# A change to a kernel

A Trainium2 kernel in raw Bass. Each change is traced through the code before it is run; then its result is given, and at the end why.

## The inputs

From the reference program:

~~~python
D_MODEL = 1024
BATCH = 1
SEQ = 1024
DEPTH = 2
HG_WIDTH = D_MODEL // 2
HG_DK = 128
HG_HEADS = HG_WIDTH // HG_DK
HG_CHUNK = 64
RW_WIDTH = D_MODEL // 2
RW_HEAD = 64
RW_HEADS = RW_WIDTH // RW_HEAD
RW_DECAY_RANK = 64
RW_ICL_RANK = 64
RW_VRES_RANK = 32
N_BRANCH = 2
HG_COLS = 4 * HG_WIDTH
RW_COLS = 4 * RW_WIDTH + RW_DECAY_RANK + RW_ICL_RANK
GATE_COLS = N_BRANCH * D_MODEL
N_IN = HG_COLS + RW_COLS + GATE_COLS
DN_ALPHA = (2 * DEPTH) ** 0.25
DN_BETA = (8 * DEPTH) ** -0.25
LN_EPS = 1e-5
RMS_EPS = 1e-6
GN_EPS = 64e-5
L2_EPS = 1e-12
LB_FLOOR = 1e-30
DEPTH_2 = 1
GRID_W = 64
CTX_LEN = 256
N_HEADS = 8
N_KV_HEADS = 2
HEAD_DIM = 64
KV_GROUP = N_HEADS // N_KV_HEADS
ATTN_WIDTH = N_HEADS * HEAD_DIM
KV_WIDTH = N_KV_HEADS * HEAD_DIM
WINDOW = 128
BLOCK = 128
ROPE_THETA = 10000.0
POOL_WINDOWS = (2, 4, 8, 16)
N_POOL_GROUPS = 4
POOL_WIDTH = D_MODEL - ATTN_WIDTH
POOL_GROUP_DIM = POOL_WIDTH // N_POOL_GROUPS
MIX_WIDTH = ATTN_WIDTH + POOL_WIDTH
N_EXPERTS = 64
def setup_inputs(seed=0):
    out = dict(first_inputs(seed))
    for name, value in second_inputs(seed + 1).items():
        if name != "x":
            out[name + "_2"] = value
    return out
def setup_inputs(seed=0):
    import zlib
    import numpy as np
    out = dict(_drawn_inputs(seed))
    spreads = {}
    factors = {'b_ada': 4.076,
     'hg_norm_g': 24.736,
     'rw_w_up': 8.0,
     'rw_a0': 5.136,
     'rw_a_up': 4.553,
     'rw_k_k': 22.843,
     'rw_k_a': 5.826,
     'rw_v0': 6.39,
     'rw_v_down': 7.797,
     'rw_v_up': 6.493,
     'rw_gn_g': 29.306,
     'rw_gn_b': 27.688,
     'attn_sink_2': 64.0}
    for name, (base, spread) in spreads.items():
        noise = np.random.default_rng([zlib.crc32(name.encode()), seed]).standard_normal(out[name].shape)
        drawn = base * np.exp(spread * noise) if base else spread * noise
        out[name] = __import__('jax').numpy.asarray(drawn.astype(out[name].dtype))
    for name, factor in factors.items():
        out[name] = (out[name] * factor).astype(out[name].dtype)
    return out
~~~

## The kernel

This version passes the check below. Parts that the changes do not touch are left out, as marked.

~~~python
import itertools
from contextlib import ExitStack
import numpy as np
import concourse.bass as bass
from concourse import mybir
F32 = mybir.dt.float32
F32R = mybir.dt.float32r
I32 = mybir.dt.int32
ALU = mybir.AluOpType
ACT = mybir.ActivationFunctionType
AX = mybir.AxisListType.X
P = 128
T = 1024
HALF = 512
D = 1024
KT = D // P
# ... lines 17 to 31 left out
def wait(eng, sem, value, unit=1):
    if isinstance(value, int):
        if value > 0:
            eng.wait_ge(sem, value)
        return
    value = eng.snap(value)
    if unit:
        eng.wait_ge(sem, unit)
    eng.wait_ge(sem, value)
# ... lines 41 to 52 left out
        self.eng, self.sem, self.base, self.n = eng, sem, 0, 0
# ... lines 54 to 64 left out
class Kernel:
    def __init__(self, nc, I, out, ctx, scratch):
        self.nc, self.I, self.out, self.ctx = nc, I, out, ctx
# ... lines 68 to 79 left out
        self.hG = nc.alloc_sbuf_tensor_at("gate_h", [P, 2, KT, HALF], F32R, offset=at_xT)
# ... lines 81 to 85 left out
        self.ps = ctx.enter_context(nc.psum_tensor("ps", [P, 8, HALF], F32))
        self.keep = keep
    def second_block(self):
# ... lines 89 to 91 left out
        self.gu0 = [self.nc.alloc_sbuf_tensor_at(f"exp_gu{u}", [P, KT, 2 * DE], F32, offset=at)
                    for u, at in enumerate((self.at_xT, self.at_mix, self.at_mix + 4 * T * 4))]
        self.wd0 = [self.nc.alloc_sbuf_tensor_at(f"exp_wd{u}", [P, 2, D], F32, offset=self.at_xT + (4 + 2 * u) * T * 4) for u in range(2)]
# ... lines 95 to 109 left out
    def sb(self, name, shape, dt=F32):
        return self.ctx.enter_context(self.k.nc.sbuf_tensor(f"s_{self.name}_{name}", shape, dt))
    def sem(self, name):
        self.sems.append(self.k.nc.alloc_semaphore(f"{self.name}_{name}"))
        return self.sems[-1]
    def block(self):
        return self.ctx.enter_context(self.k.nc.Block())
def modulation(k):
    nc, I = k.nc, k.I
# ... lines 119 to 121 left out
    with Stage(k, "ada") as s:
# ... lines 123 to 127 left out
        tiles_ready, row_ready, turned, tiles_taken, own = (s.sem(n) for n in "tiles_ready row_ready turned tiles_taken own".split())
# ... lines 129 to 193 left out
TERMS = ((0, 0), (0, 1), (1, 0))
# ... lines 195 to 199 left out
def projection(k, l):
    nc, I = k.nc, k.I
# ... lines 202 to 206 left out
    with Stage(k, f"proj{l}") as s:
# ... lines 208 to 215 left out
        hi_ready, lo_ready, half_ready = s.sem("hi_ready"), s.sem("lo_ready"), s.sem("half_ready")
# ... lines 217 to 243 left out
        def _(sp):
# ... lines 245 to 253 left out
            for i, b, cur, old in steps(sp, unrolled=True):
                n = i * NB + b
                wait(sp, lo_ready, n - NB + 1)
# ... lines 257 to 262 left out
                if 0 <= t < KT:
# ... lines 264 to 267 left out
                    sp.dma_start(k.scratch["hs"][:, y, t, :], hS[:, y, t, HALF:T].bitcast(F32)).then_inc(st_h, 16)
# ... lines 269 to 272 left out
                if KT <= t and n < KEEP + 3 * KT:
                    x = n - KEEP - 2 * KT
                    for y in range(2):
                        sp.dma_start(k.hG[:, y, x, :].bitcast(F32), hS[:, y, x, 0:HALF].bitcast(F32)).then_inc(st_g, 16)
# ... lines 277 to 279 left out
        def _(pool):
            for t in range(0, KT, 2):
                pool.wait_ge(hhi_ready, t + 1)
                pool.tensor_tensor(hS[:, 1, t], o[:, t % NB], hS[:, 0, t], ALU.subtract).then_inc(hlo_p, 1)
            for i, b, cur, old in steps(pool):
                wait(pool, hi_ready, i * NB + (b + 1))
                pool.tensor_tensor(wS[:, b, 1], w[:, b], wS[:, b, 0], ALU.subtract).then_inc(lo_ready, 1)
        @block.vector
        def _(dve):
# ... lines 289 to 291 left out
            def low(t):
                dve.wait_ge(hhi_ready, t + 1)
                dve.tensor_tensor(hS[:, 1, t], o[:, t % NB], hS[:, 0, t], ALU.subtract).then_inc(hlo_v, 1)
            for t in range(KT):
# ... lines 296 to 300 left out
                if t % 2 == 0 and t:
                    low(t - 1)
            low(KT - 1)
            for i, b, cur, old in steps(dve):
# ... lines 305 to 310 left out
                dve.tensor_copy(o[:, b, HALF:T], k.ps[:, 2 * b + 1, :]).then_inc(taken_v, 1)
# ... lines 312 to 336 left out
        def _(act):
            def high(i, b):
# ... lines 339 to 341 left out
                act.activation(wS[:, b, 0], w[:, b], ACT.Copy).then_inc(hi_ready, 1)
# ... lines 343 to 347 left out
            for i, b, cur, old in steps(act):
# ... lines 349 to 355 left out
                act.activation(o[:, b, 0:HALF], k.ps[:, 2 * b, :], ACT.Copy).then_inc(taken_a, 1)
# ... lines 357 to 362 left out
        def _(pe):
            for i, b, cur, old in steps(pe):
# ... lines 365 to 377 left out
                wait(pe, hi_ready, n + 1)
                wait(pe, lo_ready, n + 1)
# ... lines 380 to 382 left out
                for half in range(2):
                    for t in range(KT):
                        if isinstance(n, int) and n == 0 and half == 0:
# ... lines 386 to 388 left out
                        for x, y in TERMS:
                            mm = pe.matmul(k.ps[:, 6 + half if last else 2 * b + half, :], wS[:, b, x, t, :],
                                           hS[:, y, t, half * HALF:(half + 1) * HALF],
                                           start=(t == 0 and x + y == 0), stop=(t == KT - 1 and x == 1))
                    mm.then_inc(half_ready, 1)
class Gates:
    def __init__(self, k, l, s, first, count, place, banks, early=0, ahead=0):
        self.k, self.l, self.first, self.count, self.banks = k, l, first, count, banks
        self.early, self.split = early, count + ahead
        self.raw, self.w, self.before = k.wraw[place], k.wG[place], k.wG[1 - place]
        self.out = s.sb("og", [P, HALF])
        self.loaded = [s.sem("slab_loaded0"), s.sem("slab_loaded1")]
        self.split_high, self.split_low, self.done, self.taken, self.kept = (
            s.sem("slab_" + n) for n in ("high", "low", "done", "taken", "kept"))
    def part(self, g):
        u, y = (self.first + g) // 2, (self.first + g) % 2
        return u // NGATE, u % NGATE, y * (KT // 2)
    def weights(self, sp, g):
        if self.early <= g < self.split:
            n = g - self.early
            half, slab, t0 = self.part(g)
            wait(sp, self.split_low, n - 1)
            sp.dma_start(self.raw[:, n % 2], self.k.I["w_in"][self.l, CG1 + slab, :, t0:t0 + KT // 2, :]).then_inc(self.loaded[n % 2], 16)
    def high(self, act, g):
        if self.early <= g < self.split:
# ... lines 414 to 418 left out
    def low(self, pool, g):
        if self.early <= g < self.split:
            n = g - self.early
            pool.wait_ge(self.split_high, n + 1)
            pool.tensor_tensor(self.w[:, n % RING, 1], self.raw[:, n % 2], self.w[:, n % RING, 0], ALU.subtract).then_inc(self.split_low, 1)
    def piece(self, pe, g):
        if g < self.count:
            half, slab, t0 = self.part(g)
# ... lines 427 to 429 left out
            weight = self.w[:, n % RING] if n >= 0 else self.before[:, (self.first + g) % RING]
            if t0 == 0:
                wait(pe, self.taken, max([u + 1 for u in range(g // 2) if self.banks[u] == self.banks[g // 2]], default=0))
            for t in range(t0, t0 + KT // 2):
                for w, h in TERMS:
# ... lines 435 to 442 left out
    def keep(self, sp, u):
        if 2 * u < self.count:
            half, slab, t0 = self.part(2 * u)
            sp.wait_ge(self.taken, u + 1)
            sp.dma_start(self.k.scratch["gates"][half, slab % KT, :, slab // KT, :], self.out[:]).then_inc(self.kept, 16)
# ... lines 448 to 453 left out
def hgrn(k, l):
    nc, I = k.nc, k.I
# ... lines 456 to 459 left out
    with Stage(k, f"hg{l}") as s:
# ... lines 461 to 465 left out
        S = s.sb("S", [P, 2, NC, P])
# ... lines 467 to 479 left out
        sg_ready, kf_ready, qp_ready, sc_ready, sc_taken, far_taken, upd_ready, vt_ready, vt_taken, kt_ready, kt_taken, kv_ready = (
            [s.sem(f"{n}{e}") for e in range(2)] for n in
            "sg_ready kf_ready qp_ready sc_ready sc_taken far_taken upd_ready vt_ready vt_taken kt_ready kt_taken kv_ready".split())
        ld_par, ld_mask, own, own_a, small, lb_exp, st_y, ln_ready = (s.sem(n) for n in "ld_par ld_mask own own_a small lb_exp st_y ln_ready".split())
        fill = Gates(k, l, s, 0, IN_HGRN, 1, [6 + u % 2 for u in range(IN_HGRN // 2)], ahead=RING)
        near_taken, acc_ready, S_ready, o_ready, sq_ready, ms_ready, rstd_ready, ez_ready, po_taken, head_done = (
            s.sem(n) for n in "near_taken acc_ready S_ready o_ready sq_ready ms_ready rstd_ready ez_ready po_taken head_done".split())
# ... lines 487 to 541 left out
        def _(pool):
            for g in range(fill.split):
                fill.low(pool, g)
        @block.scalar
        def _(act):
            mine = Steps(act, own_a)
            def gates(h):
# ... lines 549 to 551 left out
                act.activation(F[:, e], F[:, e], ACT.Sigmoid).then_inc(sg_ready[e], 1)
# ... lines 553 to 655 left out
        def _(dve):
            mine = Steps(dve, own)
            def bounds():
                dve.wait_ge(ld_par, 16)
                mine.do(dve.tensor_tensor(tmp[:, :, 2:3], par[:, :, 0:1], par[:, :, 1:2], ALU.max))
                for c in range(2):
                    dve.tensor_tensor(tmp[:, :, c:c + 1], par[:, :, c:c + 1], tmp[:, :, 2:3], ALU.subtract).then_inc(small, 1)
# ... lines 663 to 670 left out
                mine.do(dve.tensor_tensor(tmp[:, :, 3:4], tmp[:, :, 3:4], tmp[:, :, 0:1], ALU.subtract))
                mine.mark(dve.tensor_scalar(par[:, :, REST:REST + 1], tmp[:, :, 3:4], -1.0, 1.0, ALU.mult, ALU.add))
                mine.do(dve.tensor_scalar(par[:, :, LOW:LOW + 1], tmp[:, :, 3:4], LB_FLOOR, None, ALU.max))
            def decays(h):
                e = h % 2
                dve.wait_ge(sg_ready[e], h // 2 + 1)
# ... lines 677 to 770 left out
        def _(pe):
# ... lines 772 to 845 left out
            def sums(h):
# ... lines 847 to 853 left out
                for a in range(2):
                    mm = pe.matmul((pv, pv, late, last)[h][:, a * HALF:(a + 1) * HALF], k.ones[:], t2[:, e, a * HALF:(a + 1) * HALF],
# ... lines 856 to 898 left out
def rwkv(k, l):
    nc, I = k.nc, k.I
# ... lines 901 to 908 left out
    with Stage(k, f"rw{l}") as s:
# ... lines 910 to 927 left out
        S = s.sb("S", [P, NCK, C])
# ... lines 929 to 950 left out
        def h2(ap, i):
            return ap[:, i * HALF:(i + 1) * HALF]
# ... lines 953 to 962 left out
        names = ("ld_mask ld_par ld_low ld_r ld_k ld_v ld_z ld_lora ld_vf st_v own own_a low_par low_in low_tanh pair_done ld_pm turn_m part_k part_r part_v part_z "
# ... lines 964 to 966 left out
                 "ft_taken w_ready w_taken rq_ready rq_taken yl_ready yl_taken sc_psum S_ready y_ready y_taken mu_ready ysq_in ysq_ready var_ready ln_ready rstd_ready "
                 "st_y ld_y ld_x ld_h0 ld_h1").split()
        sm = {n: s.sem(n) for n in names}
        (ld_mask, ld_par, ld_low, ld_r, ld_k, ld_v, ld_z, ld_lora, ld_vf, st_v, own, own_a, low_par, low_in, low_tanh, pair_done, ld_pm, turn_m, part_k, part_r,
# ... lines 971 to 974 left out
         y_ready, y_taken, mu_ready, ysq_in, ysq_ready, var_ready, ln_ready, rstd_ready, st_y, ld_y, ld_x, ld_h0, ld_h1) = (sm[n] for n in names)
# ... lines 976 to 978 left out
        def _(sp):
# ... lines 980 to 993 left out
            def first_values(q):
                if l:
                    wait(sp, pair_done, q - 1)
# ... lines 997 to 1052 left out
        def _(pool):
# ... lines 1054 to 1056 left out
            def last(p):
                pool.wait_ge(last_done, p + 1)
                pool.wait_ge(gate_done, p + 1)
                pool.tensor_tensor(k.yrw[:, p, :], t2[:], z[:], ALU.mult).then_inc(pair_done, 1)
# ... lines 1061 to 1067 left out
            for g in range(8):
                fill.low(pool, g)
            key_rate(0)
            fill.low(pool, 8)
            decayed_k(0)
            for g in range(9, IN_START + 2):
                fill.low(pool, g)
            for p in range(PAIRS):
                more = p + 1 < PAIRS
                g = IN_START + p * IN_PAIR
                fill.low(pool, g + 2)
                fill.low(pool, g + 3)
                if p:
                    last(p - 1)
                for x in range(4, 9):
                    fill.low(pool, g + x)
                gate(p)
                fill.low(pool, g + 9)
# ... lines 1086 to 1090 left out
        def _(act):
# ... lines 1092 to 1108 left out
            def gate_part(p):
                act.wait_ge(ld_z, 16 * (p + 1))
                wait(act, pair_done, p)
# ... lines 1112 to 1157 left out
            def identities(p):
                wait(act, y_taken, p)
# ... lines 1160 to 1284 left out
        def _(dve):
# ... lines 1286 to 1301 left out
            def mix(q, x):
                if l and x == 0:
                    dve.wait_ge(ld_vf, 16 * (q + 1))
                    dve.wait_ge(shift_v, q + 1)
                    dve.tensor_tensor(vf[:], vf[:], v[:], ALU.subtract).then_inc(vsub, 1)
# ... lines 1307 to 1430 left out
            for p in range(PAIRS):
# ... lines 1432 to 1515 left out
                dve.tensor_tensor(t2[:].rearrange("p (c h n) -> p h c n", h=2, n=C),
                                  banks(k, 2).rearrange("p (c h n) -> p h c n", h=2, n=C),
                                  Yl.rearrange("p (h c n) -> p h c n", h=2, n=C), ALU.add).then_inc(y_taken, 1)
                dve.wait_ge(y_taken, p + 1)
# ... lines 1520 to 1524 left out
        def _(pe):
# ... lines 1526 to 1564 left out
            def means(p, i):
                if i == 0:
                    pe.wait_ge(y_taken, p + 1)
# ... lines 1568 to 1667 left out
            for p in range(PAIRS):
# ... lines 1669 to 1671 left out
                wait(pe, y_taken, p)
# ... lines 1673 to 1823 left out
def merge(k, l):
    nc, I = k.nc, k.I
    NJ = D // P
    NM = 2 * NJ
    with Stage(k, f"mix{l}") as s:
        mS = s.sb("mS", [P, 2, KT, HALF], F32R)
        gate, lnp = s.sb("gate", [P, KT]), s.sb("lnp", [P, 2, KT])
        yS = s.sb("yS", [P, 2, KT, HALF], F32R)
        w, wS = s.sb("w", [P, 2, KT, P]), s.sb("wS", [P, 2, 2, KT, P], F32R)
        sg, tmp = s.sb("sg", [P, 2, 2, HALF]), s.sb("tmp", [P, HALF])
        t = s.sb("t", [P, 2, HALF])
        sq, rstd = s.sb("sq", [P, KT, HALF]), s.sb("rstd", [P, HALF])
# ... lines 1836 to 1838 left out
        (gate_ready, hi_ready, lo_ready, slab_done, ys_ready, sg_ready, m_ready, mul_done, high_ready, low_ready, t_ready, x_ready,
         mean_ready, xc_ready, sq_ready, var_ready, own_a, rstd_ready, own) = (s.sem(n) for n in (
             "gate_ready hi_ready lo_ready slab_done ys_ready sg_ready m_ready mul_done high_ready low_ready t_ready x_ready "
             "mean_ready xc_ready sq_ready var_ready own_a rstd_ready own").split())
# ... lines 1843 to 1851 left out
        def cut(hf):
            return slice(hf * HALF, (hf + 1) * HALF)
        @block.sync
        def _(sp):
            def slab(z):
                hf, out, j, b = z // (2 * NJ), z // NJ % 2, z % NJ, z % 2
                wait(sp, lo_ready, z - 1)
# ... lines 1859 to 1883 left out
        def _(pool):
            for z in range(4 * NJ):
                pool.wait_ge(hi_ready, z + 1)
                pool.tensor_tensor(wS[:, z % 2, 1], w[:, z % 2], wS[:, z % 2, 0], ALU.subtract).then_inc(lo_ready, 1)
        @block.scalar
        def _(act):
            mine = Steps(act, own_a)
            def gates(m):
                b = m % 2
                act.wait_ge(ld_sg[b], 16 * (m // 2 + 1))
                act.activation(sg[:, b], sg[:, b], ACT.Sigmoid).then_inc(sg_ready, 1)
            def high(z):
                if z < 4 * NJ:
# ... lines 1897 to 1899 left out
                    act.activation(wS[:, z % 2, 0], w[:, z % 2], ACT.Copy).then_inc(hi_ready, 1)
# ... lines 1901 to 1912 left out
            def deviation(hf):
                act.wait_ge(var_ready, hf + 1)
                mine.do(act.activation(rstd[:], k.ps[:, 6, :], ACT.Ln, scale=1.0 / D, bias=LN_EPS))
# ... lines 1916 to 1937 left out
        def _(dve):
# ... lines 1939 to 1941 left out
            def merged(m):
                hf, j, b = m // NJ, m % NJ, m % 2
                dve.wait_ge(sg_ready, m + 1)
# ... lines 1945 to 1954 left out
                dve.tensor_tensor(mS[:, 1, j], tmp[:], mS[:, 0, j], ALU.subtract).then_inc(low_ready, 1)
            def inputs(hf, x):
                dve.wait_ge(yh_ready, hf * KT + x + 1)
                dve.tensor_tensor(yS[:, 1, x], k.mix[:, x, cut(hf)], yS[:, 0, x], ALU.subtract).then_inc(yl_ready, 1)
# ... lines 1959 to 1962 left out
            def centre(hf):
                dve.wait_ge(mean_ready, hf + 1)
                dve.wait_ge(x_ready, (hf + 1) * NJ)
                for j in range(KT):
                    dve.scalar_tensor_tensor(k.xT[:, j, cut(hf)], k.ps[:, 7, :], -1.0 / D, k.xT[:, j, cut(hf)], ALU.mult, ALU.add)\
# ... lines 1968 to 1996 left out
        def _(pe):
            def branches(m):
                hf, j, b = m // NJ, m % NJ, m % 2
                z = at(hf, j, 0)
                pe.wait_ge(hi_ready, z + 1)
                pe.wait_ge(lo_ready, z + 1)
                wait(pe, m_ready, 2 * (m - 1))
                for x in range(KT):
                    if j == 0:
                        pe.wait_ge(yl_ready, hf * KT + x + 1)
                    for u, v in TERMS:
# ... lines 2008 to 2012 left out
            def product(q):
                z, b = at(q // NJ, q % NJ, 1), q % 2
                pe.wait_ge(hi_ready, z + 1)
                pe.wait_ge(lo_ready, z + 1)
                wait(pe, t_ready, q - 1)
                for x in range(KT):
                    if q % NJ == 0:
                        pe.wait_ge(low_ready, q + x + 1)
                    for u, v in TERMS:
# ... lines 2022 to 2056 left out
PAD = 8
C2 = 2 * NADA1
def rms_modulated(k, name, jobs, loads=(), needs=(), sums=None):
    nc, I = k.nc, k.I
    with Stage(k, name) as s:
# ... lines 2062 to 2064 left out
        ld, sq_ready, ss_ready, own_a, rstd_ready, own, scaled, done = (
            s.sem(n) for n in "ld sq_ready ss_ready own_a rstd_ready own scaled done".split())
# ... lines 2067 to 2073 left out
        def _(act):
# ... lines 2075 to 2080 left out
            for i, (src, dst, N, g, c, v) in enumerate(jobs):
                wait(act, ss_ready, i + 1 if sums is None else 0)
                ss = banks(k, 2 * i if sums is None else sums)[:, 0:N]
                mine.do(act.activation(rstd[:, i, 0:N], ss, ACT.Ln, scale=1.0 / D, bias=EPS))
# ... lines 2085 to 2089 left out
        def _(pe):
            for i, (src, dst, N, g, c, v) in enumerate(jobs if sums is None else ()):
                for j in range(KT):
                    pe.wait_ge(sq_ready, i * KT + j + 1)
                    for a in range(0, N, HALF):
                        n = min(HALF, N - a)
# ... lines 2096 to 2108 left out
def attention(k, hcT, wkv, ld_kv):
    nc, I = k.nc, k.I
# ... lines 2111 to 2115 left out
    with Stage(k, "attn") as s:
# ... lines 2117 to 2122 left out
        S = s.sb("S", [P, NS, 2, SW])
# ... lines 2124 to 2129 left out
        (ld_c, ld_b, p_done, raw_ready, rot_ready, rot_taken, cos_done, rope_done, kc_ready, kc_taken, v_ready, v_taken,
         s_ready, sink_done, loc_done, ctx_done, max_ready, e_ready, rec_done, p_ready, pt_ready, pt_act, pt_dve, o_ready, o_taken) = (
            s.sem(n) for n in names.split())
# ... lines 2133 to 2142 left out
        def _(sp):
# ... lines 2144 to 2153 left out
            for p in range(NSPARE):
                n = (SLOT_BLOCKS - NE_BLOCKS) // NSPARE
                sp.dma_start(spare[:, p * n + NE_BLOCKS:(p + 1) * n + NE_BLOCKS, :],
                             k.xT[:, 0:1, :].to_broadcast([P, n, D])).then_inc(st_spare, 16)
# ... lines 2158 to 2259 left out
        def _(pe):
            def projected(bank, wt):
                for half in range(2):
                    for t in range(KT):
                        mm = pe.matmul(k.ps[:, bank + half, :], wt[:, t, :], k.hT2[:, t, half * HALF:(half + 1) * HALF],
                                       start=(t == 0), stop=(t == KT - 1))
                mm.then_inc(p_done, 1)
            def rotated(x):
                pe.wait_ge(raw_ready, x + 1)
                wait(pe, rot_taken, x)
                for half in range(2):
                    mm = pe.matmul(k.ps[:, 4 + half, :], rot[:], raw[:, x % 2, half * HALF:(half + 1) * HALF], start=True, stop=True)
# ... lines 2272 to 2344 left out
def pooling(k):
    nc, I = k.nc, k.I
    NG = len(POOLS)
    with Stage(k, "pool") as s:
# ... lines 2349 to 2353 left out
        p_ready, p_taken, d_ready, y_ready, y_taken, own = (s.sem(n) for n in "p_ready p_taken d_ready y_ready y_taken own".split())
# ... lines 2355 to 2366 left out
        def _(pe):
            def product(g):
                pe.wait_ge(d_ready, g + 1)
                if g:
                    pe.wait_ge(y_taken, g)
                for half in range(2):
                    mm = pe.matmul(k.ps[:, 4 + half, :], pw[:, g, :], ws[:, 0, half * HALF:(half + 1) * HALF], start=True, stop=True)
                mm.then_inc(y_ready, 1)
            for g in range(NG):
# ... lines 2376 to 2378 left out
                for half in range(2):
                    for t in range(KT):
                        mm = pe.matmul(k.ps[:, 2 * (g % 2) + half, :], w[:, g % 2, t, :], k.hT2[:, t, half * HALF:(half + 1) * HALF],
# ... lines 2382 to 2387 left out
        def _(act):
            act.wait_ge(own, 1)
            for g in range(NG):
# ... lines 2391 to 2394 left out
                if g:
                    act.wait_ge(ld_c, 48)
                    act.wait_ge(y_ready, g)
                    act.activation(k.mix[:, 4 + g - 1, :], banks(k, 4), ACT.Copy, scale=scale[:, g - 1:g]).then_inc(y_taken, 1)
            act.wait_ge(y_ready, NG)
            act.activation(k.mix[:, 3 + NG, :], banks(k, 4), ACT.Copy, scale=scale[:, NG - 1:NG]).then_inc(y_taken, 1)
        @block.vector
        def _(dve):
# ... lines 2403 to 2405 left out
            for g, win in enumerate(POOLS):
# ... lines 2407 to 2415 left out
                first = PAD - win // 2
                mine.do(dve.tensor_tensor(ws[:, (g + 1) % 2, 0:T], src[:, first:first + T], inv[:, g], ALU.mult))
                dve.tensor_tensor(ws[:, 0, 0:T], ws[:, (g + 1) % 2, 0:T], pp[:, g % 2, PAD:PAD + T], ALU.subtract).then_inc(d_ready, 1)
                dve.wait_ge(d_ready, g + 1)
def project_out(k):
    nc, I = k.nc, k.I
    with Stage(k, "out") as s:
# ... lines 2423 to 2434 left out
        def _(pe):
            for j in range(KT):
# ... lines 2437 to 2439 left out
                for half in range(2):
                    for t in range(KT):
                        mm = pe.matmul(k.ps[:, 2 * (j % 2) + half, :], w[:, j % 2, t, :], k.mix[:, t, half * HALF:(half + 1) * HALF],
# ... lines 2443 to 2445 left out
            for half in range(2):
                pe.matmul(k.ps[:, 6 + half, :], k.ones[:], total[:, half * HALF:(half + 1) * HALF], start=True, stop=True)
# ... lines 2448 to 2469 left out
DE = 256
# ... lines 2471 to 2474 left out
STREAMS = 4
# ... lines 2476 to 2488 left out
def route(k):
    nc, I = k.nc, k.I
    acc = k.mix
    with Stage(k, "route") as s:
# ... lines 2493 to 2511 left out
        hrow = s.sb("hrow", [P, 2, D])
        wgu, wd = s.sb("wgu", [P, 2, 2, KT, P]), s.sb("wd", [P, 2, D])
        aT = s.sb("aT", [P, 2, T])
        sg = hrow[:, 0]
        names = ("ld_wr ld_c ld_s ld_d lg_ready sc_ready own mask_ready rank_ready hot_ready hot_done eb_ready st_eb ld_back "
                 "h_ready h_taken st_h0 st_h1 g_ready u_ready sg_ready act_ready d_ready d_taken st_x")
        (ld_wr, ld_c, ld_s, ld_d, lg_ready, sc_ready, own, mask_ready, rank_ready, hot_ready, hot_done, eb_ready, st_eb,
         ld_back, h_ready, h_taken, st_h0, st_h1, g_ready, u_ready, sg_ready, act_ready, d_ready, d_taken, st_x) = (
            s.sem(n) for n in names.split())
# ... lines 2521 to 2524 left out
        def _(sp):
# ... lines 2526 to 2529 left out
            sp.dma_start(wd[:], I["ws_down"]).then_inc(ld_d, 16)
# ... lines 2531 to 2541 left out
        def _(act):
# ... lines 2543 to 2551 left out
            for f in range(2):
                act.wait_ge(g_ready, f + 1)
                if f:
                    act.wait_ge(act_ready, f)
                act.wait_ge(st_h[0], 16 * NTT // 2)
                act.activation(sg, banks(k, 2), ACT.Sigmoid).then_inc(sg_ready, 1)
                act.wait_ge(sg_ready, 2 * f + 1)
                act.activation(aT[:, f], banks(k, 2), ACT.Copy).then_inc(sg_ready, 1)
# ... lines 2560 to 2565 left out
        def _(dve):
# ... lines 2567 to 2569 left out
            def shared(f):
                dve.wait_ge(sg_ready, 2 * f + 2)
                tt(aT[:, f], aT[:, f], sg, ALU.mult)
                dve.wait_ge(u_ready, f + 1)
                dve.tensor_tensor(aT[:, f], aT[:, f], banks(k, 4), ALU.mult).then_inc(act_ready, 1)
# ... lines 2575 to 2626 left out
            tt(nb[:], end[:], nb[:], ALU.subtract)
# ... lines 2628 to 2670 left out
            mine.mark(dve.memset(same[:], 0.0))
            mine.do(dve.tensor_scalar(ebw[:, 1], ebw[:, 0], float(P), pidx[:, 0:1], ALU.mult, ALU.add))
            mine.mark(dve.tensor_copy(k.widx[:, 0], ebw[:, 1]))
            tt(same[:, 1:NBLK], ebw[:, 0, 1:NBLK], ebw[:, 0, 0:NBLK - 1], ALU.is_equal)
            mine.do(dve.scalar_tensor_tensor(k.widx[:, 1], same[:], float(FAR), ebw[:, 1], ALU.mult, ALU.add))
        @block.tensor
        def _(pe):
            pe.wait_ge(ld_wr, 16)
            for i in range(NTT):
                for t in range(KT):
                    mm = pe.matmul(k.ps[:, 0, i * NE:(i + 1) * NE], k.hT2[:, t, i * P:(i + 1) * P], wr[:, t, :],
                                   start=(t == 0), stop=(t == KT - 1))
            mm.then_inc(lg_ready, 1)
            for i in range(NTT):
                if i >= 2:
                    pe.wait_ge(h_taken, i - 1)
                for t in range(KT):
                    tr = pe.transpose(k.ps[:, 2 + 2 * (i % 2) + t // 4, (t % 4) * P:(t % 4 + 1) * P],
                                      k.hT2[:, t, i * P:(i + 1) * P], k.eye[:])
                tr.then_inc(h_ready, 1)
            pe.wait_ge(h_taken, NTT)
            pe.wait_ge(ld_s, 16)
            def gate_up(f):
                for m in range(2):
                    for half in range(2):
                        for t in range(KT):
                            mm = pe.matmul(k.ps[:, 2 + 2 * m + half, :], wgu[:, m, f, t, :],
                                           k.hT2[:, t, half * HALF:(half + 1) * HALF], start=(t == 0), stop=(t == KT - 1))
                    mm.then_inc((g_ready, u_ready)[m], 1)
            gate_up(0)
            pe.wait_ge(ld_c, 80)
            pe.wait_ge(mask_ready, 1)
            for i in range(NTT):
                for m in range(i):
                    pe.matmul(k.ps[:, 6, i * NE:(i + 1) * NE], k.ones[:], mask[:, m], start=(m == 0), stop=False)
                pe.matmul(k.ps[:, 6, i * NE:(i + 1) * NE], causal[:], mask[:, i], start=(i == 0), stop=True)
            for i in range(NTT):
                mm = pe.matmul(k.ps[:, 7, 0:NE], k.ones[:], mask[:, i], start=(i == 0), stop=(i == NTT - 1))
            mm.then_inc(rank_ready, 1)
            pe.wait_ge(act_ready, 1)
            gate_up(1)
            for i in range(NTT):
                pe.wait_ge(hot_ready, 2 * i + 2)
                for j in range(TOPK):
                    mm = pe.matmul(k.ps[:, 1, 0:NBLK], atrow[:, i % 2, j], atblk[:, i % 2, j],
                                   start=(i == 0 and j == 0), stop=(i == NTT - 1 and j == TOPK - 1))
                mm.then_inc(hot_done, 1)
            pe.wait_ge(act_ready, 2)
            pe.wait_ge(ld_d, 16)
            for i in range(NTT):
                if i >= 2:
                    pe.wait_ge(d_taken, i - 1)
                for half in range(2):
                    for f in range(2):
                        mm = pe.matmul(k.ps[:, 2 + 2 * (i % 2) + half, :], aT[:, f, i * P:(i + 1) * P],
                                       wd[:, f, half * HALF:(half + 1) * HALF], start=(f == 0), stop=(f == 1))
                mm.then_inc(d_ready, 1)
def experts(k):
    nc, I = k.nc, k.I
    PR = KT // 2
    with Stage(k, "exp") as s:
# ... lines 2732 to 2748 stand in the diff
        w_gu, w_down = I["w_gu"].rearrange("e p k n -> (e p) (k n)"), I["w_down"].rearrange("e p f n -> (e p) (f n)")
        def first(i, u):
            return isinstance(i, int) and i == 0 and u == 0
        def after(i, u, n):
            return i + (u + n) // STREAMS, (u + n) % STREAMS
        @block.sync
        def _(sp):
            for i, last, starts in used_rounds(sp, k):
                for u in range(STREAMS):
                    wait(sp, y_taken, i * STREAMS + (u + 1))
# ... lines 2759 to 2766 stand in the diff
                        for t in range(NTT):
                            sp.dma_start(k.mix[:, t], k.scratch["shared"][t]).then_inc(ld_res, 16)
            sp.wait_ge(ld_res, 16 * (KT + NTT))
        @block.gpsimd
        def _(pool):
            copied, following, bound = (pool.alloc_register(n) for n in ("copied", "following", "bound"))
            pool.reg_mov(bound, NE * P - 1)
            pool.memset(none[:], 0).then_inc(none_ready, 1)
            pool.wait_ge(none_ready, 1)
            pool.reg_mov(following, 1)
            def settled(ins):
                ins.then_inc(idx_ready, 1)
                pool.reg_mov(copied, following)
                pool.wait_ge(idx_ready, copied)
                pool.reg_add(following, copied, 1)
            def rows(i, u, starts):
                wait(pool, ld_x[u % 2], i * (8 * STREAMS) + 16 * (u // 2), 16)
                wait(pool, xtr_ready, i * STREAMS + (u - 1))
                settled(pool.tensor_copy(idx[:, u % 2:u % 2 + 1], k.idx[:, bass.ds(i + starts[u], 1)]))
                pool.indirect_dma_start(x[:, u % 2, :], None, hrow, bass.IndirectOffsetOnAxis(ap=idx[:, u % 2:u % 2 + 1], axis=0))\
                    .then_inc(ld_x[u % 2], 16)
            def fetch(dst, at, src, landed):
                pool.indirect_dma_start(dst, None, src, bass.IndirectOffsetOnAxis(ap=at, axis=0), bounds_check=bound, oob_is_err=False)\
                    .then_inc(landed, 16)
            def gate_up(i, u, starts):
                wait(pool, ld_gu[u], i * 16, 16)
# ... lines 2793 to 2805 stand in the diff
                if isinstance(i, int) and i == 0:
                    rows(0, 0, starts)
                    gate_up(0, 0, starts)
                    rows(0, 1, starts)
                    for u in range(1, STREAMS):
                        gate_up(0, u, starts)
                        down(0, u - 1, starts)
                    rows(0, 2, starts)
                for u in range(STREAMS):
                    if not last:
# ... lines 2816 to 2826 stand in the diff
                wait(pool, st_y[b], i * (8 * STREAMS) + 8 * STREAMS, 16)
        @block.scalar
        def _(act):
            def rows_high(j, i, u):
                wait(act, xtr_ready, j + 1)
                wait(act, pair_done, (j - 1) * PR)
                act.activation(xS[:, u % 2, 0].rearrange("p t n -> p (t n)"), banks(k, 0), ACT.Copy).then_inc(xhi_ready, 1)
            def high(j, i, u, pr):
                if pr == 0:
                    wait(act, ld_gu[u], i * 16 + 16, 16)
                wait(act, pair_done, j * PR + (pr + 1 - PR))
                act.activation(wS[:, pr, 0], gu[u][:, 2 * pr:2 * pr + 2], ACT.Copy).then_inc(hi_ready, 1)
# ... lines 2839 to 2850 stand in the diff
                act.activation(y[:, u % 2, :], banks(k, 4), ACT.Copy).then_inc(y_taken, 1)
            high(0, 0, 0, 0)
            rows_high(0, 0, 0)
            for pr in range(1, PR):
                high(0, 0, 0, pr)
            for i, last, starts in used_rounds(act, k):
                for u in range(STREAMS):
                    j = i * STREAMS + u
                    more = not (last and u == STREAMS - 1)
                    if not (isinstance(i, int) and j < 2):
                        output(j - 2, *after(i - 1, u, STREAMS - 2))
                    if more:
                        rows_high(j + 1, *after(i, u, 1))
                    if not first(i, u):
                        turned(j - 1)
                        down_high(j - 1, *after(i - 1, u, STREAMS - 1))
                    for pr in range(PR):
                        if pr == PR - 1:
                            wait(act, pair_done, j * PR + PR)
                            wait(act, act_ready, j - 1)
                            act.activation(sg[:, u % 2], k.ps[:, 2 if u % 2 == 0 else 6, 0:DE], ACT.Sigmoid).then_inc(sg_ready, 1)
                        if more:
                            high(j + 1, *after(i, u, 1), pr)
            output(j - 1, i, STREAMS - 2)
            turned(j)
            down_high(j, i, STREAMS - 1)
            output(j, i, STREAMS - 1)
        @block.vector
        def _(dve):
            def rows_low(j, u):
                wait(dve, xhi_ready, j + 1)
                dve.tensor_tensor(xS[:, u % 2, 1].rearrange("p t n -> p (t n)"), banks(k, 0), xS[:, u % 2, 0].rearrange("p t n -> p (t n)"),
                                  ALU.subtract).then_inc(xlo_ready, 1)
            def low(j, u, pr):
                wait(dve, hi_ready, j * PR + (pr + 1))
# ... lines 2886 to 2896 stand in the diff
                low(0, 0, pr)
            for i, last, starts in used_rounds(dve, k):
                for u in range(STREAMS):
                    j = i * STREAMS + u
                    more = not (last and u == STREAMS - 1)
                    if more:
                        rows_low(j + 1, (u + 1) % STREAMS)
                    if not first(i, u):
                        turned(j - 1)
                        down_low(j - 1, (u - 1) % STREAMS)
                    for pr in range(PR):
                        if pr == PR - 1:
                            g = k.ps[:, 2 if u % 2 == 0 else 6, :]
                            wait(dve, sg_ready, j + 1)
                            dve.tensor_tensor(sg[:, u % 2], sg[:, u % 2], g[:, 0:DE], ALU.mult).then_inc(sgg_ready, 1)
                            wait(dve, sgg_ready, j + 1)
                            wait(dve, atr_ready, j - 1)
                            dve.tensor_tensor(a[:, u % 2], sg[:, u % 2], g[:, DE:2 * DE], ALU.mult).then_inc(act_ready, 1)
                        if more:
                            low(j + 1, (u + 1) % STREAMS, pr)
            turned(j)
            down_low(j, STREAMS - 1)
        @block.tensor
        def _(pe):
            def turn_x(j, i, u):
                wait(pe, ld_x[u % 2], i * (8 * STREAMS) + 16 * (u // 2 + 1), 16)
                wait(pe, xhi_ready, j)
                wait(pe, xlo_ready, j)
                for t in range(KT):
                    tr = pe.transpose(k.ps[:, t // 4, (t % 4) * P:(t % 4 + 1) * P], x[:, u % 2, t * P:(t + 1) * P], k.eye[:])
                tr.then_inc(xtr_ready, 1)
# ... lines 2928 to 2933 stand in the diff
            def gate_up(j, u):
                wait(pe, xhi_ready, j + 1)
                wait(pe, xlo_ready, j + 1)
                wait(pe, act_ready, j - 1)
                for pr in range(PR):
                    wait(pe, lo_ready, j * PR + (pr + 1))
                    for t in range(2):
                        for h, w in TERMS:
# ... lines 2942 to 2958 stand in the diff
                for u in range(STREAMS):
                    j = i * STREAMS + u
                    if not (last and u == STREAMS - 1):
                        turn_x(j + 1, *after(i, u, 1))
                    if not first(i, u):
# ... lines 2964 to 2972 stand in the diff
    NBUF = 6
    with Stage(k, "comb") as s:
        y = s.sb("y", [P, NBUF, D])
        fg, rstd = s.sb("fg", [P, KT]), s.sb("rstd", [P, 2, P])
        sq, nx, o = (k.hT2[:, n:n + 2].rearrange("p b (t n) -> p b t n", t=KT) for n in (0, 2, 4))
        ld_y = [s.sem(f"ld_y{b}") for b in range(NBUF)]
        names = "ld_g summed turned x_ready sq_ready ss_ready own_a rstd_ready n_ready o_ready last_ready"
        (ld_g, summed, turned, x_ready, sq_ready, ss_ready, own_a, rstd_ready, n_ready, o_ready, last_ready) = (s.sem(n) for n in names.split())
        st_o = [s.sem("st_o0"), s.sem("st_o1")]
        block = s.block()
        def tile(i):
            return slice(i * P, (i + 1) * P)
        @block.sync
        def _(sp):
            sp.dma_start(fg[:], I["final_g"]).then_inc(ld_g, 16)
            for i in range(NTT):
                if i < NTT - 1:
                    sp.wait_ge(o_ready, i + 1)
                else:
                    sp.wait_ge(last_ready, 1)
                sp.dma_start(k.out[:, :, tile(i)].rearrange("j p t -> p j t"), o[:, i % 2]).then_inc(st_o[i % 2], 16)
            for b in range(2):
                sp.wait_ge(st_o[b], 16 * NTT // 2)
        @block.gpsimd
        def _(pool):
            for i in range(NTT):
                for j in range(TOPK):
                    n = i * TOPK + j
                    if n >= NBUF:
                        pool.wait_ge(summed, n - NBUF + 1)
                    pool.indirect_dma_start(y[:, n % NBUF, :], None, k.scratch["yrow"],
                                            bass.IndirectOffsetOnAxis(ap=k.slot[:, i, j:j + 1], axis=0)).then_inc(ld_y[n % NBUF], 16)
        @block.vector
        def _(dve):
            def to_residual(i):
                dve.wait_ge(turned, i + 1)
                for t in range(KT):
                    ins = dve.scalar_tensor_tensor(k.xT[:, t, tile(i)], k.ps[:, 2 * (i % 2) + t // 4, (t % 4) * P:(t % 4 + 1) * P],
                                                   k.cond[:, C2 + 5 * KT + t, 1:2], k.xT[:, t, tile(i)], ALU.mult, ALU.add)
                ins.then_inc(x_ready, 1)
            def scaled(i):
                dve.wait_ge(rstd_ready, i + 1)
                dve.wait_ge(x_ready, i + 1)
                if i < NTT - 1:
                    wait(dve, o_ready, i - 1)
                    dve.tensor_tensor(nx[:, i % 2], k.xT[:, :, tile(i)], rstd[:, i % 2].unsqueeze(1).to_broadcast([P, KT, P]), ALU.mult)\
                       .then_inc(n_ready, 1)
                else:
                    dve.wait_ge(ld_g, 16)
                    wait(dve, st_o[i % 2], 16 * (i // 2))
                    for t in range(KT):
                        ins = dve.scalar_tensor_tensor(o[:, i % 2, t], k.xT[:, t, tile(i)], fg[:, t:t + 1], rstd[:, i % 2],
                                                       ALU.mult, ALU.mult)
                    ins.then_inc(last_ready, 1)
            for i in range(NTT):
                for j in range(TOPK):
                    n = i * TOPK + j
                    dve.wait_ge(ld_y[n % NBUF], 16 * (n // NBUF + 1))
                    if j:
                        dve.wait_ge(summed, n)
                    dve.scalar_tensor_tensor(acc[:, i], y[:, n % NBUF, :], k.gates[:, i, j:j + 1], acc[:, i],
                                             ALU.mult, ALU.add).then_inc(summed, 1)
# ... lines 3035 to 3060 left out
        def _(act):
            mine = Steps(act, own_a)
            def deviation(i):
# ... lines 3064 to 3068 left out
                mine.do(act.activation(rstd[:, i % 2], k.ps[:, 4 + i % 2, 0:P], ACT.Ln, scale=1.0 / D, bias=EPS))
# ... lines 3070 to 3081 left out
def program(nc, I, out):
    with ExitStack() as ctx:
        scratch = {
            "proj": nc.dram_tensor("proj", (NSCAN, P, T), F32).ap(),
            "vfirst": nc.dram_tensor("vfirst", (PAIRS, P, T), F32).ap(),
            "hs": nc.dram_tensor("hs", (P, 2, KT, HALF), F32).ap(),
            "x1": nc.dram_tensor("x1", (KT, P, T), F32).ap(),
            "shared": nc.dram_tensor("shared", (NTT, P, D), F32).ap(),
            "yh": nc.dram_tensor("yh", (HG, P, T), F32).ap(),
            "gates": nc.dram_tensor("gates", (2, KT, P, 2, HALF), F32).ap(),
            "ebd": nc.dram_tensor("ebd", (NBLK, 1), I32).ap(),
            "hrow": nc.dram_tensor("hrow", (T, D), F32).ap(),
            "yrow": nc.dram_tensor("yrow", (NBLK * P, D), F32).ap(),
# ... lines 3095 to 3214 left out
def kernel(**inputs):
# ... lines 3216 to 3229 left out
    return np.ascontiguousarray(r.results[0]["out_0_dram"].reshape(D, T).T)[None]
~~~

## The check

Each version is built for the chip and then run in the instruction-level simulator with its race detector on. The run must end, and the outputs must be finite and agree with the reference within bounds. A version can fail by a data race, a semaphore race, a deadlock, NaN or inf, wrong values, a read of memory that it has not written, or a refusal by the build. The simulator fills memory that was never written with NaN and refuses most reads of bytes that still belong to an earlier tile.

## Change 1, to the kernel above

~~~diff
--- before.py
+++ after.py
@@ -2732,17 +2732,17 @@
         gu = k.gu0 + [s.sb(f"gu{u}", [P, KT, 2 * DE]) for u in range(3, STREAMS)]
         wd = k.wd0 + [s.sb(f"wd{u}", [P, 2, D]) for u in range(2, STREAMS)]
         wS = s.sb("wS", [P, PR, 2, 2, 2 * DE], F32R)
-        dS = s.sb("dS", [P, 2, 2, D], F32R)
+        dS = s.sb("dS", [P, 2, D], F32R)
         x, y, xS = k.hT2[:, 0:2], k.hT2[:, 2:4], k.xS
         idx, widx, didx = s.sb("idx", [P, 2], I32), s.sb("widx", [P, STREAMS], I32), s.sb("didx", [P, STREAMS], I32)
         none = s.sb("none", [P, 1], I32)
         sg, a = s.sb("sg", [P, 2, DE]), s.sb("a", [P, 2, DE])
-        aS = s.sb("aS", [P, 2, 2, P], F32R)
+        aS, aT = s.sb("aS", [P, 2, P], F32R), s.sb("aT", [P, P])
         ld_gu, ld_wd = ([s.sem(f"{n}{u}") for u in range(STREAMS)] for n in ("ld_gu", "ld_wd"))
         ld_x, st_y = ([s.sem(f"{n}{b}") for b in range(2)] for n in ("ld_x", "st_y"))
-        names = "idx_ready xtr_ready xhi_ready xlo_ready hi_ready lo_ready pair_done sg_ready sgg_ready act_ready atr_ready at_taken down_ready y_taken ld_res none_ready dhi_ready dlo_ready dlo_pool alo_ready"
+        names = "idx_ready xtr_ready xhi_ready xlo_ready hi_ready lo_ready pair_done sg_ready sgg_ready act_ready atr_ready at_taken down_ready y_taken ld_res none_ready dhi_ready dlo_ready alo_ready"
         (idx_ready, xtr_ready, xhi_ready, xlo_ready, hi_ready, lo_ready, pair_done, sg_ready, sgg_ready, act_ready, atr_ready, at_taken,
-         down_ready, y_taken, ld_res, none_ready, dhi_ready, dlo_ready, dlo_pool, alo_ready) = (s.sem(n) for n in names.split())
+         down_ready, y_taken, ld_res, none_ready, dhi_ready, dlo_ready, alo_ready) = (s.sem(n) for n in names.split())
         block = s.block()
         yrow = k.scratch["yrow"].rearrange("(p b) n -> p b n", p=P)
         hrow = k.scratch["hrow"]
@@ -2759,8 +2759,7 @@
                     sp.dma_start(yrow[:, bass.ds(i + starts[u], 1), :], y[:, u % 2:u % 2 + 1, :]).then_inc(st_y[u % 2], 16)
                     if last and u == 1:
                         wait(sp, lo_ready, i * (STREAMS * PR) + PR)
-                        wait(sp, dlo_ready, i * STREAMS + 2)
-                        wait(sp, dlo_pool, i * STREAMS + 2)
+                        wait(sp, down_ready, i * STREAMS + 2)
                         for t in range(KT):
                             sp.dma_start(k.xT[:, t], k.scratch["x1"][t]).then_inc(ld_res, 16)
                         wait(sp, lo_ready, i * (STREAMS * PR) + 3 * PR)
@@ -2793,13 +2792,9 @@
                 wait(pool, lo_ready, i * (STREAMS * PR) + (PR * (u + 1) - STREAMS * PR))
                 settled(pool.tensor_copy(widx[:, u:u + 1], k.widx[:, 0 if isinstance(i, int) and i == 0 else 1, bass.ds(i + starts[u], 1)]))
                 fetch(gu[u][:].rearrange("p k n -> p (k n)"), widx[:, u:u + 1], w_gu, ld_gu[u])
-            def low(j, u):
-                wait(pool, dhi_ready, j * 2 + 2)
-                pool.tensor_tensor(dS[:, 1, 1], wd[u][:, 1], dS[:, 1, 0], ALU.subtract).then_inc(dlo_pool, 1)
             def down(i, u, starts):
                 wait(pool, ld_wd[u], i * 16, 16)
-                wait(pool, dlo_ready, i * STREAMS + (u + 1 - STREAMS))
-                wait(pool, dlo_pool, i * STREAMS + (u + 1 - STREAMS))
+                wait(pool, down_ready, i * STREAMS + (u + 1 - STREAMS))
                 settled(pool.tensor_tensor(didx[:, u:u + 1], widx[:, u:u + 1], none[:], ALU.add))
                 fetch(wd[u][:].rearrange("p f n -> p (f n)"), didx[:, u:u + 1], w_down, ld_wd[u])
             for i, last, starts in used_rounds(pool, k):
@@ -2816,11 +2811,8 @@
                         gate_up(i + 1, u, starts)
                     if not (last and u):
                         rows(*after(i, u, 3), starts)
-                    if not first(i, u):
-                        low(i * STREAMS + (u - 1), (u - 1) % STREAMS)
                     if not (last and u):
                         down(*after(i, u, 3), starts)
-            low(i * STREAMS + (STREAMS - 1), STREAMS - 1)
             pool.reg_sub(copied, following, 1)
             pool.wait_ge(idx_ready, copied)
             for b in range(2):
@@ -2839,12 +2831,12 @@
             def turned(j):
                 wait(act, atr_ready, j + 1)
                 wait(act, down_ready, j)
-                act.activation(aS[:, 0].rearrange("p f n -> p (f n)"), k.ps[:, 3, 0:DE], ACT.Copy).then_inc(at_taken, 1)
+                act.activation(aS[:, 0], k.ps[:, 3, 0:P], ACT.Copy)
+                act.activation(aT[:], k.ps[:, 3, P:DE], ACT.Copy).then_inc(at_taken, 1)
             def down_high(j, i, u):
                 wait(act, ld_wd[u], i * 16 + 16, 16)
                 wait(act, down_ready, j)
-                for f in range(2):
-                    act.activation(dS[:, f, 0], wd[u][:, f], ACT.Copy).then_inc(dhi_ready, 1)
+                act.activation(dS[:, 0], wd[u][:, 0], ACT.Copy).then_inc(dhi_ready, 1)
             def output(j, i, u):
                 wait(act, down_ready, j + 1)
                 wait(act, st_y[u % 2], i * (8 * STREAMS) + 16 * (u // 2), 16)
@@ -2886,11 +2878,10 @@
                 dve.tensor_tensor(wS[:, pr, 1], gu[u][:, 2 * pr:2 * pr + 2], wS[:, pr, 0], ALU.subtract).then_inc(lo_ready, 1)
             def turned(j):
                 wait(dve, at_taken, j + 1)
-                dve.tensor_tensor(aS[:, 1].rearrange("p f n -> p (f n)"), k.ps[:, 3, 0:DE], aS[:, 0].rearrange("p f n -> p (f n)"),
-                                  ALU.subtract).then_inc(alo_ready, 1)
+                dve.tensor_tensor(aS[:, 1], k.ps[:, 3, 0:P], aS[:, 0], ALU.subtract).then_inc(alo_ready, 1)
             def down_low(j, u):
-                wait(dve, dhi_ready, j * 2 + 1)
-                dve.tensor_tensor(dS[:, 0, 1], wd[u][:, 0], dS[:, 0, 0], ALU.subtract).then_inc(dlo_ready, 1)
+                wait(dve, dhi_ready, j + 1)
+                dve.tensor_tensor(dS[:, 1], wd[u][:, 0], dS[:, 0], ALU.subtract).then_inc(dlo_ready, 1)
             low(0, 0, 0)
             rows_low(0, 0)
             for pr in range(1, PR):
@@ -2928,6 +2919,7 @@
             def turn_a(j, u):
                 wait(pe, act_ready, j + 1)
                 wait(pe, alo_ready, j)
+                wait(pe, at_taken, j)
                 for f in range(2):
                     tr = pe.transpose(k.ps[:, 3, f * P:(f + 1) * P], a[:, u % 2, f * P:(f + 1) * P], k.eye[:])
                 tr.then_inc(atr_ready, 1)
@@ -2942,17 +2934,16 @@
                             mm = pe.matmul(k.ps[:, 2 if u % 2 == 0 else 6, :], xS[:, u % 2, h, 2 * pr + t, :], wS[:, pr, w, t, :],
                                            start=(pr == 0 and t == 0 and h + w == 0), stop=(pr == PR - 1 and t == 1 and h == 1))
                     mm.then_inc(pair_done, 1)
-            def down(j):
+            def down(j, u):
+                wait(pe, at_taken, j + 1)
                 wait(pe, alo_ready, j + 1)
                 wait(pe, y_taken, j)
                 wait(pe, dlo_ready, j + 1)
-                for f in range(2):
-                    if f:
-                        wait(pe, dlo_pool, j + 1)
-                    for half in range(2):
-                        for h, w in TERMS:
-                            mm = pe.matmul(k.ps[:, 4 + half, :], aS[:, h, f, :], dS[:, f, w, half * HALF:(half + 1) * HALF],
-                                           start=(f == 0 and h + w == 0), stop=(f == 1 and h == 1))
+                for half in range(2):
+                    for h, w in TERMS:
+                        pe.matmul(k.ps[:, 4 + half, :], aS[:, h, :], dS[:, w, half * HALF:(half + 1) * HALF], start=(h + w == 0), stop=False)
+                for half in range(2):
+                    mm = pe.matmul(k.ps[:, 4 + half, :], aT[:], wd[u][:, 1, half * HALF:(half + 1) * HALF], start=False, stop=True)
                 mm.then_inc(down_ready, 1)
             turn_x(0, 0, 0)
             for i, last, starts in used_rounds(pe, k):
@@ -2964,9 +2955,9 @@
                         turn_a(j - 1, (u - 1) % STREAMS)
                     gate_up(j, u)
                     if not first(i, u):
-                        down(j - 1)
+                        down(j - 1, (u - 1) % STREAMS)
             turn_a(j, STREAMS - 1)
-            down(j)
+            down(j, STREAMS - 1)
 def combine(k):
     nc, I = k.nc, k.I
     acc = k.mix
~~~

### Trace

1. The hunks in order.
- Tiles: `dS` goes from `[P, 2, 2, D]` to `[P, 2, D]`, `aS` from `[P, 2, 2, P]` to `[P, 2, P]`, and F32 `aT` `[P, P]` is new. `dlo_pool` is removed.
- Sync: the `k.xT` reload waits on `down_ready` instead of `dlo_ready` and `dlo_pool`.
- Pool: `low` is removed, and `down` waits on `down_ready`.
- Pool loop: both calls of `low` are gone.
- Scalar: `turned` makes two copies from bank 3, with one increment. `down_high` makes one copy and one `dhi_ready`.
- Vector: residuals are made only for block f=0, and the `dhi_ready` count is j+1.
- Tensor: `turn_a` also waits on `at_taken`. `down(j, u)` runs six F32R matmuls and two F32 matmuls into banks 4 and 5. Its calls pass u.

2. Space and names. Per partition `dS` drops from 16 KiB to 8 KiB, `aS` from 2 KiB to 1 KiB, and `aT` adds 512 B, so the total shrinks. `aT` also exists in the route stage, but `sb` prefixes the stage name. Every printed wait and increment of `dlo_pool` is deleted along with its allocation. The remaining calls of `low` lie in the vector block, which defines its own.

3. Shapes. `turn_a` writes `k.ps[:, 3, f * P:(f + 1) * P]`, so columns 0:128 hold features 0..127 and 128:256 hold features 128..255. `aS[:, 0]` takes `0:P` and `aT` takes `P:DE`; both are 128 wide. The f=1 product uses `aT[:]` [128,128] against `wd[u][:, 1, half]` [128,512], and the f=0 product uses `dS` built from `wd[u][:, 0]`. The blocks pair correctly.

4. Is an F32 by F32 matmul of 512 columns legal here? The route stage does exactly that with its own F32 `aT` and `wd`, into one bank per half. Each single matmul has two operands of one dtype: F32R `aS` with `dS`, F32 `aT` with `wd`. The Trainium skill (PSUM page) describes accumulation as governed by the bits of the bank. It names no operand dtype as a condition, and both kinds write fp32.

5. Flags. For half 0, terms (0,0), (0,1), (1,0) carry start True, False, False into bank 4. Half 1 does the same in bank 5. Then each bank gets one more matmul with `start=False, stop=True`. The groups are in different banks, so the start in bank 5 does not clear bank 4. The sum is f=0 hi·hi + hi·lo + lo·hi, plus f=1 in plain F32. The f=1 part loses no term; it is at least as accurate as the split.

6. Two scalar copies with one increment: can `at_taken` rise before `aS[:, 0]` lands? The second copy carries it, and the Trainium skill calls the ScalarE queue strict FIFO. The second copy does not read the first's output, so there is no same-engine read after write. The increment sits on an engine instruction, not on a nop. The vector engine waits `at_taken` ≥ j+1 before reading both bank 3 and `aS[:, 0]`, so neither its read of bank 3 nor its operand overlaps the scalar copies.

7. Bank 3 rewritten too soon? `turn_a(j)` now waits `alo_ready` ≥ j and `at_taken` ≥ j. For j=0 both are integer 0 and skipped. For j=1 it waits for one scalar pair and one vector read of j=0. In a middle trip, j=4i+2, the value is symbolic and at least 1, so the preliminary `wait_ge(sem, 1)` is harmless. Both readers have finished.

8. Reuse of `aS`, `aT`, `dS`. `turned(j)` and `down_high(j)` each wait `down_ready` ≥ j, which rises after the last matmul of `down(j-1)`. That matmul is the last reader of `aT`, and the earlier matmuls complete in program order. `aS[:, 1]` is written after `at_taken` j+1, which follows the same wait; `dS[:, 1]` follows `dhi_ready` j+1, likewise. With one `dhi_ready` per j, the third expert (j=2) waits for 3, which is exactly its own copy.

9. The new read: the tensor engine reads `wd[u][:, 1]` directly. Has the DMA landed? `down(j, u)` waits `dlo_ready` ≥ j+1. That comes from the vector op behind `dhi_ready` j+1, whose scalar copy follows `wait(act, ld_wd[u], i * 16 + 16, 16)`. The full 16 covers the whole of `wd[u]`. The u passed is right: at j=4i+0 the call is `down(j - 1, 3)`, at u=1 it is stream 0, and the tail passes `STREAMS - 1`.

10. Overwriting `wd[u]`. The prefetch for (i,u) waits `down_ready` ≥ 4i+u-3. The slot's previous user is j=4i+u-4, whose `down` raises the count to 4i+u-3. At i=0 the values are -3..0 and skipped. At i=1, u=0 the value is 1. The bound is exact, and scalar and vector readers come before that matmul through `dlo_ready`. A fetch skipped by the bounds check keeps the same expert's rows, f=1 included, since nothing writes into `wd`.

11. Final reload of `k.xT`. Its 32 KiB hold `gu[0]` (first 16 KiB), `wd[0]` (next 8) and `wd[1]` (last 8). The last user of `wd[1]` is j=4i+1, and the wait is `down_ready` ≥ 4i+2. `gu[0]` is covered by `lo_ready` ≥ 16i+4. The earlier sync wait on `y_taken` 4i+2 already implies the former.

12. Can the later pool wait close a cycle? At pool step (i,u), `down(*after(i, u, 3))` needs `down_ready` ≥ 4i+u, that is `down(4i+u-1)`, issued in tensor trip j=4i+u.
- That trip needs `turn_x(j+1)`, whose rows pool issued at its step j-2.
- It needs `gate_up(j)`, whose weights were issued at step j-4.
- It needs `ld_wd` for j-1, issued at step j-4.
- `y_taken` ≥ j-1 comes from scalar `output(j-2)`, which stands before `turned(j-1)` there and needs only `down(j-2)` and an earlier store.

The first trips: the prologue issues down loads for streams 0 to 2 with no wait, and step (0,0) asks 0. Step (0,1) asks 1, met by `down(0)` in trip 1, whose rows 2 and gu 1 came from the prologue. In the last round no downs follow step u=0, and the tail `down(4i+3)` uses that step's load. No cycle appears.

13. Scalar and tensor engines at the tail. `output(j-1)`, `turned(j)`, `down_high(j)`, `output(j)` meet `turn_a(j)`, `down(j)`. `turn_a(j)` needs `at_taken` ≥ j, given by `turned(j-1)` in the last trip. `down(j)` needs `y_taken` ≥ j, given by `output(j-1)` first. `turned(j)` needs `down_ready` ≥ j from `down(j-1)`. It drains.

14. The pool engine's index path: `didx` is still written by `settled` before each fetch and guarded by `ld_wd[u]`. Deleting `low` removes a reader of `wd` and `dS` only. The final pool waits on `idx_ready` and `st_y` keep their counts.

15. Weighing. No fault was found. The riskiest new access is the tensor engine's direct read of `wd[u][:, 1]`, closed before by `wait(pe, dlo_ready, j + 1)` and after by the pool's `wait(pool, down_ready, i * STREAMS + (u + 1 - STREAMS))`. A residual doubt remains over mixed F32R and F32 matmuls in one accumulation group, which the Trainium skill does not say anything against. The forecast is a pass.

Verdict before the run: it passes the check (chance of passing: 90 in 100).

### Result

The version passed the check. It also gave the right result on a Trainium2 chip.

## Why change 1 passed

A near version failed with a data race:

~~~text
PsumBankConflict: PSUM bank conflict (core 0): DVE READ(ps) and the earlier Activation READ(ps) both use PSUM bank 3, partitions 0-31, and nothing orders them: the earlier instruction is Activation instruction #1260 and engine DVE is only synchronized with Activation instructions through #1259.
Prior Instruction I-27841 : ACT Activation out=[dt.float32@s_exp_aT_set:[[128, 128], [1, 128]]] in=[dt.float32@ps_set+1664:[[4096, 128], [1, 128]], 0, 1, 0] func=ActivationFunctionType.Copy  update:S[exp_at_taken]++1
[cut]
~~~

From that version to this one:

~~~diff
--- before.py
+++ after.py
@@ -2741,7 +2741,7 @@
         ld_gu, ld_wd = ([s.sem(f"{n}{u}") for u in range(STREAMS)] for n in ("ld_gu", "ld_wd"))
         ld_x, st_y = ([s.sem(f"{n}{b}") for b in range(2)] for n in ("ld_x", "st_y"))
-        names = "idx_ready xtr_ready xhi_ready xlo_ready hi_ready lo_ready pair_done sg_ready sgg_ready act_ready atr_ready at_taken down_ready y_taken ld_res none_ready dhi_ready dlo_ready alo_ready ahi_ready"
+        names = "idx_ready xtr_ready xhi_ready xlo_ready hi_ready lo_ready pair_done sg_ready sgg_ready act_ready atr_ready at_taken down_ready y_taken ld_res none_ready dhi_ready dlo_ready alo_ready"
         (idx_ready, xtr_ready, xhi_ready, xlo_ready, hi_ready, lo_ready, pair_done, sg_ready, sgg_ready, act_ready, atr_ready, at_taken,
-         down_ready, y_taken, ld_res, none_ready, dhi_ready, dlo_ready, alo_ready, ahi_ready) = (s.sem(n) for n in names.split())
+         down_ready, y_taken, ld_res, none_ready, dhi_ready, dlo_ready, alo_ready) = (s.sem(n) for n in names.split())
         block = s.block()
         yrow = k.scratch["yrow"].rearrange("(p b) n -> p b n", p=P)
@@ -2832,5 +2832,5 @@
                 wait(act, atr_ready, j + 1)
                 wait(act, down_ready, j)
-                act.activation(aS[:, 0], k.ps[:, 3, 0:P], ACT.Copy).then_inc(ahi_ready, 1)
+                act.activation(aS[:, 0], k.ps[:, 3, 0:P], ACT.Copy)
                 act.activation(aT[:], k.ps[:, 3, P:DE], ACT.Copy).then_inc(at_taken, 1)
             def down_high(j, i, u):
@@ -2878,5 +2878,5 @@
                 dve.tensor_tensor(wS[:, pr, 1], gu[u][:, 2 * pr:2 * pr + 2], wS[:, pr, 0], ALU.subtract).then_inc(lo_ready, 1)
             def turned(j):
-                wait(dve, ahi_ready, j + 1)
+                wait(dve, at_taken, j + 1)
                 dve.tensor_tensor(aS[:, 1], k.ps[:, 3, 0:P], aS[:, 0], ALU.subtract).then_inc(alo_ready, 1)
             def down_low(j, u):
~~~

The easiest place to break is bank 3 in `turned`. The scalar engine reads `k.ps[:, 3, 0:P]` into `aS[:, 0]`, then `k.ps[:, 3, P:DE]` into `aT`. The vector engine then reads `k.ps[:, 3, 0:P]`. The columns of the second copy and the vector read are disjoint, but the bank is the same.

In this version the only increment sits on the second copy, `.then_inc(at_taken, 1)`, and `wait(dve, at_taken, j + 1)` holds the vector read behind both copies. The near version put `ahi_ready` on the first copy and let the vector engine wait on that. The message shows this pair: the earlier instruction is the copy into `s_exp_aT_set` at element 1664, which is 3·512+128, and DVE is synchronized only through #1259 while that copy is #1260.

The deciding rule is in the message and on the Trainium skill's PSUM page: two engines may not use one bank and quadrant at once, reads against reads included. The near version on a chip is not run; by that page a collision there is likely.

The direct read of `wd[u][:, 1]` is held by `wait(pe, dlo_ready, j + 1)`, which leads back to the full `ld_wd[u]` count. Its reload is held by `wait(pool, down_ready, i * STREAMS + (u + 1 - STREAMS))`.

The trace in hindsight. The forecast was right. Step 6 decided it: it places the increment on the second copy and keeps the vector read of bank 3 clear of both copies. Steps 9 and 10 close the new direct read of `wd`; their counts, 16i+16 landed and 4i+u-3 downs, recount correctly.

Step 14 is false in "removes a reader of `wd` and `dS` only": the deleted `low` also wrote `dS[:, 1, 1]`. No printed reader needs that write now, as `down` takes `wd[u][:, 1]` instead.

Step 15 left open whether F32R and F32 matmuls may share one accumulation group. The build and simulator took it, and the chip run gave the right result, which settles it for these shapes.

To carry over. When one copy out of a PSUM bank is split into two on one engine, check that another engine's access to the same bank and quadrant is ordered with both copies, as here by a wait on the last of them, even if it needs only the first one's data and reads other columns.
